# A change to a kernel

A Trainium2 kernel in raw Bass for eight cores. Each change is traced through the code before it is run; then its result is given, and at the end why.

## The inputs

From the reference program:

~~~python
D_MODEL = 1024
BATCH = 8
SEQ = 4096
DEPTH = 4
N_MIXERS = 3
GRID_W = 64
D_FF = 2816
NORM_EPS = 1e-6
POOL_WINDOWS = (2, 4, 8, 16)
N_POOL_GROUPS = 4
POOL_GROUP = D_MODEL // N_POOL_GROUPS
N_FOURIER_GROUPS = 4
FOURIER_GROUP = D_MODEL // N_FOURIER_GROUPS
HEAD_DIM = 128
N_Q_HEADS = D_MODEL // HEAD_DIM
N_KV_HEADS = N_Q_HEADS // 4
Q_PER_KV = N_Q_HEADS // N_KV_HEADS
D_Q = N_Q_HEADS * HEAD_DIM
D_KV = N_KV_HEADS * HEAD_DIM
Q_BLOCK = 128
ROPE_THETA = 10000.0
kernel_name = "hybrid_pool_fourier_gqa_macaron_encoder"
def setup_inputs(seed: int = 0) -> dict:
    key = jax.random.key(seed)
    ks = jax.random.split(key, 24)
    n_pool = len(range(0, DEPTH, N_MIXERS))
    n_fourier = len(range(1, DEPTH, N_MIXERS))
    n_attn = len(range(2, DEPTH, N_MIXERS))
    def nrm(k, shape, fan_in):
        return jax.random.normal(k, shape, jnp.float32) * (fan_in ** -0.5)
    def gain(k, shape):
        return 1.0 + 0.02 * jax.random.normal(k, shape, jnp.float32)
    def small(k, shape):
        return 0.01 * jax.random.normal(k, shape, jnp.float32)
    return {
        'x': jax.random.normal(ks[0], (BATCH, SEQ, D_MODEL), jnp.float32),
        'ffn1_norm': gain(ks[1], (DEPTH, D_MODEL)),
        'ffn1_w_gate': nrm(ks[2], (DEPTH, D_MODEL, D_FF), D_MODEL),
        'ffn1_w_up': nrm(ks[3], (DEPTH, D_MODEL, D_FF), D_MODEL),
        'ffn1_w_down': nrm(ks[4], (DEPTH, D_FF, D_MODEL), D_FF),
        'mixer_norm': gain(ks[5], (DEPTH, D_MODEL)),
        'ffn2_norm': gain(ks[6], (DEPTH, D_MODEL)),
        'ffn2_w_gate': nrm(ks[7], (DEPTH, D_MODEL, D_FF), D_MODEL),
        'ffn2_w_up': nrm(ks[8], (DEPTH, D_MODEL, D_FF), D_MODEL),
        'ffn2_w_down': nrm(ks[9], (DEPTH, D_FF, D_MODEL), D_FF),
        'pool_w': nrm(ks[10], (n_pool, N_POOL_GROUPS, POOL_GROUP, POOL_GROUP), POOL_GROUP),
        'pool_b': small(ks[11], (n_pool, N_POOL_GROUPS, POOL_GROUP)),
        'pool_scale': gain(ks[12], (n_pool, D_MODEL)),
        'fourier_w': nrm(ks[13], (n_fourier, D_MODEL, D_MODEL), D_MODEL),
        'fourier_b': small(ks[14], (n_fourier, D_MODEL)),
        'attn_w_qkv': nrm(ks[15], (n_attn, D_MODEL, D_Q + 2 * D_KV), D_MODEL),
        'attn_q_norm': gain(ks[16], (n_attn, HEAD_DIM)),
        'attn_k_norm': gain(ks[17], (n_attn, HEAD_DIM)),
        'attn_w_o': nrm(ks[18], (n_attn, D_Q, D_MODEL), D_Q),
        'final_norm': gain(ks[19], (D_MODEL,)),
    }
~~~

## The kernel

This version passes the check below. Parts that the changes do not touch are left out, as marked.

~~~python
import numpy as np
import ml_dtypes
from contextlib import ExitStack
import concourse.bass as bass
import concourse.mybir as mybir
from concourse.bass_utils import run_bass_kernel_spmd
F32 = mybir.dt.float32
BF16 = mybir.dt.bfloat16
AF = mybir.ActivationFunctionType
ALU = mybir.AluOpType
D = 1024
S = 4096
NB = 8
DFF = 2816
NJ = DFF // 128
NC = D // 128
DEPTH = 4
EPS = 1e-6
BF16_NP = ml_dtypes.bfloat16
class Buf:
    __slots__ = ("name", "lw", "rd")
    def __init__(self, name):
        self.name = name
        self.lw = None
        self.rd = []
class Op:
    __slots__ = ("eng", "fn", "deps", "signal", "val", "sem", "is_dma")
    def __init__(self, eng, fn):
        self.eng = eng
        self.fn = fn
        self.deps = []
        self.signal = False
        self.val = None
        self.sem = None
        self.is_dma = False
class Rec:
    CE = ("pe", "act", "dve", "pool")
    def __init__(self, nc, es, tag):
        self.nc = nc
        self.es = es
        self.tag = tag
        self.ops = {e: [] for e in ("pe", "act", "dve", "pool", "sp")}
        self.all_sems = []
        self.esem = {e: self._alloc(f"{tag}_s_{e}") for e in self.CE}
        self.dsem = {}
    def _alloc(self, name):
        h = self.nc.alloc_semaphore(name=name)
        self.all_sems.append(h)
        return h
    def _dma_sem(self, name):
        if name not in self.dsem:
            self.dsem[name] = [self._alloc(f"{self.tag}_d_{name}"), 0]
        return self.dsem[name]
# ... lines 54 to 75 left out
    def op(self, eng, fn, reads=(), writes=()):
        o = Op(eng, fn)
        self._hazards(o, reads, writes)
        self.ops[eng].append(o)
        return o
    def dma(self, queue, fn, sem, reads=(), writes=()):
        o = Op(queue, fn)
        o.is_dma = True
        s = self._dma_sem(sem)
        s[1] += 16
        o.sem = s[0]
        o.val = s[1]
        self._hazards(o, reads, writes)
        self.ops[queue].append(o)
        return o
    def emit(self, final_waits=()):
# ... lines 92 to 102 left out
        def run(eng, name, extra=()):
# ... lines 104 to 118 left out
        with nc.Block() as block:
            @block.tensor
            def _(eng):
                run(eng, "pe")
            @block.scalar
            def _(eng):
                run(eng, "act")
            @block.vector
            def _(eng):
                run(eng, "dve")
            @block.gpsimd
            def _(eng):
                run(eng, "pool")
            @block.sync
            def _(eng):
                run(eng, "sp", final_waits)
        nc.all_engine_barrier()
        nc.clear_and_free_semaphores(self.all_sems)
        nc.all_engine_barrier()
def mm_group(R, out_ap, pairs, reads, bank):
    n = len(pairs)
    last = None
    for i, (l, r) in enumerate(pairs):
        def fn(eng, l=l, r=r, i=i):
            return eng.matmul(out_ap, l, r, start=(i == 0), stop=(i == n - 1))
        if i == 0:
            last = R.op("pe", fn, reads=reads, writes=[bank])
        else:
            last = R.op("pe", fn, reads=reads if i == n - 1 else (), writes=[bank])
    return last
class NormCtx:
    def __init__(self, nc, es, tag, nslots=2, W=512, ss=None, ss_b=None):
        self.ns = nslots
        self.W = W
        self.xs = [es.enter_context(nc.sbuf_tensor(f"{tag}_xs{i}", [128, NC, W], F32)) for i in range(nslots)]
        self.xs_b = [Buf(f"xs{i}") for i in range(nslots)]
        self.sq = es.enter_context(nc.sbuf_tensor(f"{tag}_sq", [128, NC, W], BF16))
        self.sq_b = Buf("sq")
        self.ms = [es.enter_context(nc.sbuf_tensor(f"{tag}_ms{i}", [128, W], F32)) for i in range(2)]
        self.ms_b = [Buf(f"ms{i}") for i in range(2)]
        self.ones = es.enter_context(nc.sbuf_tensor(f"{tag}_ones", [128, 128], BF16))
        self.ones_b = Buf("ones")
        if ss is None:
            nb = (W + 511) // 512
            self.ss = es.enter_context(nc.psum_tensor(f"{tag}_ssps", [128, 512 * nb], F32))
# ... lines 164 to 167 left out
def norm_init(R, N):
    R.op("dve", lambda eng: eng.memset(N.ones[:], 1.0), writes=[N.ones_b])
def norm_thunks(R, N, loader, gain_ap, h_out, h_buf, gain_buf, info=None):
# ... lines 171 to 173 left out
    W = N.W
    xs, xb = N.xs[i], N.xs_b[i]
    ms, mb = N.ms[mi], N.ms_b[mi]
    if info is not None:
        info["xs"], info["xb"] = xs, xb
    th = []
    def t_load():
        loader(R, xs, xb, i)
        R.op("act", lambda eng: eng.activation(out=N.sq[:], in_=xs[:], func=AF.Square),
             reads=[xb], writes=[N.sq_b])
    th.append(t_load)
    def t_mm():
        for c0 in range(0, W, 512):
            c1 = min(W, c0 + 512)
            mm_group(R, N.ss[:, c0:c1], [(N.ones[:], N.sq[:, c, c0:c1]) for c in range(NC)],
                     reads=[N.sq_b, N.ones_b], bank=N.ss_b)
# ... lines 190 to 192 left out
        reads=[N.ss_b], writes=[mb]))
# ... lines 194 to 197 left out
        th.append(lambda c=c: R.op("dve", lambda eng: eng.scalar_tensor_tensor(
            out=h_out[:, c, :], in0=xs[:, c, :], scalar=gain_ap[:, c:c + 1], in1=ms[:],
            op0=ALU.mult, op1=ALU.mult),
            reads=[xb, mb, gain_buf], writes=[h_buf]))
    return th
def norm_subtile(R, N, loader, gain_ap, h_out, h_buf, gain_buf):
    info = {}
    for t in norm_thunks(R, N, loader, gain_ap, h_out, h_buf, gain_buf, info):
        t()
    return info["xs"], info["xb"]
def std_loader(src_v, t0):
    def ld(R, xs, xb, i):
        R.dma("sp", lambda eng: eng.dma_start(out=xs[:], in_=src_v[:, :, t0:t0 + 512]),
              f"xs{i}", writes=[xb])
    return ld
def ffn_phase(nc, tag, src, dst, wg, wu, wd, gain, T=1024, final_out=False):
    NS = T // 512
    src_v = src.rearrange("(c p) t -> p c t", p=128)
    dst_v = dst.rearrange("(c p) t -> p c t", p=128)
    with ExitStack() as es:
        R = Rec(nc, es, tag)
        sb = lambda name, shape, dt: es.enter_context(nc.sbuf_tensor(f"{tag}_{name}", shape, dt))
        ps = lambda name: es.enter_context(nc.psum_tensor(f"{tag}_{name}", [128, 512], F32))
        N = NormCtx(nc, es, tag)
        g_sb = sb("gain", [128, NC], F32)
        g_b = Buf("gain")
# ... lines 224 to 227 left out
        NW = 3
# ... lines 229 to 232 left out
        NWD = 2
# ... lines 234 to 237 left out
        NX = 3
        xr = [sb(f"xr{i}", [128, 512], F32) for i in range(NX)]
        xr_b = [Buf(f"xr{i}") for i in range(NX)]
        xo = [sb(f"xo{i}", [128, 512], F32) for i in range(NX)]
# ... lines 242 to 250 left out
        stores = []
# ... lines 252 to 255 left out
        kx = 0
        NST = S // T
        def norm_list(st):
            th = []
            for n in range(NS):
                th += norm_thunks(R, N, std_loader(src_v, st * T + n * 512), g_sb,
                                  hTs[st % 2][:, :, n * 512:(n + 1) * 512], hTs_b[st % 2][n], g_b)
            return th
        for t in norm_list(0):
            t()
        for st in range(NST):
# ... lines 267 to 323 left out
        R.emit(final_waits=list(last.values()))
def final_norm_phase(nc, tag, src, dst, gain):
    src_v = src.rearrange("(c p) t -> p c t", p=128)
    dst_v = dst.rearrange("(c p) t -> p c t", p=128)
    with ExitStack() as es:
        R = Rec(nc, es, tag)
        N = NormCtx(nc, es, tag)
        g_sb = es.enter_context(nc.sbuf_tensor(f"{tag}_gain", [128, NC], F32))
        g_b = Buf("gain")
        ho = [es.enter_context(nc.sbuf_tensor(f"{tag}_ho{i}", [128, NC, 512], F32)) for i in range(2)]
# ... lines 334 to 336 left out
        stores = []
# ... lines 338 to 345 left out
        R.emit(final_waits=list(last.values()))
POOL_W = (2, 4, 8, 16)
def pool_phase(nc, tag, src, dst, wp, bp, sp_, gain, pinv):
    H = 8
    W = 512 + 2 * H
    src_v = src.rearrange("(c p) t -> p c t", p=128)
    dst_v = dst.rearrange("(c p) t -> p c t", p=128)
    with ExitStack() as es:
        R = Rec(nc, es, tag)
        sb = lambda name, shape, dt: es.enter_context(nc.sbuf_tensor(f"{tag}_{name}", shape, dt))
        N = NormCtx(nc, es, tag, W=W)
        g_sb = sb("gain", [128, NC], F32); g_b = Buf("gain")
        b_sb = sb("pb", [128, NC], F32); b_b = Buf("pb")
# ... lines 359 to 363 left out
        NSC = 2
# ... lines 365 to 370 left out
        t1 = [sb(f"t1_{i}", [128, 512], F32) for i in range(2)]
        t1_b = [Buf(f"t1_{i}") for i in range(2)]
        ot = [sb(f"ot{i}", [128, NC, 512], F32) for i in range(2)]
        ot_b = [Buf(f"ot{i}") for i in range(2)]
        yps = [es.enter_context(nc.psum_tensor(f"{tag}_yps{i}", [128, 512], F32)) for i in range(2)]
# ... lines 376 to 385 left out
        stores = []
        ksc = 0
        ky = 0
        NT = S // 512
        for it in range(NT):
            t0 = it * 512
            def loader(R, xs, xb, i, it=it, t0=t0):
                if it == 0:
                    R.op("dve", lambda eng: eng.memset(xs[:, :, 0:H], 0.0), writes=[xb])
                    R.dma("sp", lambda eng: eng.dma_start(out=xs[:, :, H:W], in_=src_v[:, :, 0:512 + H]),
                          f"xs{i}", writes=[xb])
                elif it == NT - 1:
                    R.op("dve", lambda eng: eng.memset(xs[:, :, W - H:W], 0.0), writes=[xb])
                    R.dma("sp", lambda eng: eng.dma_start(out=xs[:, :, 0:W - H], in_=src_v[:, :, t0 - H:S]),
                          f"xs{i}", writes=[xb])
                else:
                    R.dma("sp", lambda eng: eng.dma_start(out=xs[:], in_=src_v[:, :, t0 - H:t0 + 512 + H]),
                          f"xs{i}", writes=[xb])
# ... lines 404 to 458 left out
        R.emit(final_waits=list(last.values()))
def _evac(R, k, out_ap, in_ap, reads, writes):
    if k % 2 == 0:
        R.op("act", lambda eng: eng.activation(out=out_ap, in_=in_ap, func=AF.Copy), reads=reads, writes=writes)
    else:
        R.op("dve", lambda eng: eng.tensor_copy(out=out_ap, in_=in_ap), reads=reads, writes=writes)
def fourier_phase(nc, tag, src, dst, wf, bf, gain, ccsc, cstab, fscr):
    src_v = src.rearrange("(c p) t -> p c t", p=128)
    dst_v = dst.rearrange("(c p) t -> p c t", p=128)
    f_v = fscr.rearrange("(c p) t -> p c t", p=128)
    NSC = S // 128
    with ExitStack() as es0:
        AB = es0.enter_context(nc.sbuf_tensor(f"{tag}_AB", [128, NSC, 4, 512], BF16))
        with ExitStack() as es:
            t1 = tag + "a"
            R = Rec(nc, es, t1)
            sb = lambda name, shape, dt: es.enter_context(nc.sbuf_tensor(f"{t1}_{name}", shape, dt))
            N = NormCtx(nc, es, t1, nslots=1)
            g_sb = sb("gain", [128, NC], F32); g_b = Buf("gain")
# ... lines 478 to 480 left out
            abp = [es.enter_context(nc.psum_tensor(f"{t1}_abp{i}", [128, 512], F32)) for i in range(4)]
# ... lines 482 to 502 left out
        with ExitStack() as es:
            t2 = tag + "b"
            R = Rec(nc, es, t2)
            sb = lambda name, shape, dt: es.enter_context(nc.sbuf_tensor(f"{t2}_{name}", shape, dt))
            NTB = 3
# ... lines 508 to 511 left out
            acc = [es.enter_context(nc.psum_tensor(f"{t2}_acc{i}", [128, 512], F32)) for i in range(8)]
# ... lines 513 to 543 left out
    with ExitStack() as es:
        t3 = tag + "c"
        R = Rec(nc, es, t3)
        sb = lambda name, shape, dt: es.enter_context(nc.sbuf_tensor(f"{t3}_{name}", shape, dt))
# ... lines 548 to 553 left out
        ot = [sb(f"ot{i}", [128, NC, 512], F32) for i in range(2)]
        ot_b = [Buf(f"ot{i}") for i in range(2)]
        zps = [es.enter_context(nc.psum_tensor(f"{t3}_zps{i}", [128, 512], F32)) for i in range(2)]
# ... lines 557 to 560 left out
        stores = []
# ... lines 562 to 581 left out
        R.emit(final_waits=list(last.values()))
HD = 128
NQH = 8
NKVH = 2
def attn_phase(nc, tag, src, dst, wqkv, wo, qkg, gain, rotm, cstab):
    src_v = src.rearrange("(c p) t -> p c t", p=128)
    dst_v = dst.rearrange("(c p) t -> p c t", p=128)
    NT = S // 512
    NKC = S // 128
    class Ctx:
        pass
    def common(R, es, t, need_q):
        C = Ctx()
        sb = lambda name, shape, dt: es.enter_context(nc.sbuf_tensor(f"{t}_{name}", shape, dt))
        ps = lambda name: es.enter_context(nc.psum_tensor(f"{t}_{name}", [128, 512], F32))
        C.sb, C.ps = sb, ps
        C.SS = ps("ss"); C.SS_b = Buf("ss")
        C.N = NormCtx(nc, es, t, nslots=1, ss=C.SS, ss_b=C.SS_b)
        C.A = [ps(f"A{i}") for i in range(2)]; C.A_b = [Buf(f"A{i}") for i in range(2)]
        C.ROT = ps("rot"); C.ROT_b = Buf("rot")
        C.g_sb = sb("gain", [128, NC], F32); C.g_b = Buf("gain")
        C.qkg_sb = sb("qkg", [128, 2], F32); C.qkg_b = Buf("qkg")
        C.rot_sb = sb("rotm", [128, 128], BF16); C.rotm_b = Buf("rotm")
        C.hT = [sb(f"hT{i}", [128, NC, 512], BF16) for i in range(2)]; C.hT_b = [Buf(f"hT{i}") for i in range(2)]
        C.cs = [sb(f"cs{i}", [128, 2, 512], F32) for i in range(2)]; C.cs_b = [Buf(f"cs{i}") for i in range(2)]
        C.sqh = [sb(f"sqh{i}", [128, 512], BF16) for i in range(2)]; C.sqh_b = [Buf(f"sqh{i}") for i in range(2)]
        C.qg = [sb(f"qg{i}", [128, 512], BF16) for i in range(2)]; C.qg_b = [Buf(f"qg{i}") for i in range(2)]
        C.rs = [sb(f"rs{i}", [128, 512], F32) for i in range(2)]; C.rs_b = [Buf(f"rs{i}") for i in range(2)]
        C.ta = [sb(f"ta{i}", [128, 512], F32) for i in range(2)]; C.ta_b = [Buf(f"ta{i}") for i in range(2)]
        C.tb = [sb(f"tb{i}", [128, 512], F32) for i in range(2)]; C.tb_b = [Buf(f"tb{i}") for i in range(2)]
        C.na = 0
        C.nn = 0
        norm_init(R, C.N)
        R.dma("sp", lambda eng: eng.dma_start(out=C.g_sb[:], in_=gain), "c0", writes=[C.g_b])
        R.dma("sp", lambda eng: eng.dma_start(out=C.qkg_sb[:], in_=qkg), "c1", writes=[C.qkg_b])
        R.dma("pool", lambda eng: eng.dma_start(out=C.rot_sb[:], in_=rotm), "c2", writes=[C.rotm_b])
        return C
    def rope_p1(R, C, src_ps, src_b, gcol):
        i = C.nn % 2
        C.nn += 1
        R.op("act", lambda eng: eng.activation(out=C.sqh[i][:], in_=src_ps, func=AF.Square),
             reads=[src_b], writes=[C.sqh_b[i]])
        R.op("act", lambda eng: eng.activation(out=C.qg[i][:], in_=src_ps, func=AF.Identity,
                                               scale=C.qkg_sb[:, gcol:gcol + 1]),
             reads=[src_b, C.qkg_b], writes=[C.qg_b[i]])
        return i
    def rope_p2(R, C, i, is_q, ci, out_ap, out_b):
        N = C.N
        R.op("pe", lambda eng: eng.matmul(C.SS[:], N.ones[:], C.sqh[i][:], start=True, stop=True),
             reads=[C.sqh_b[i], N.ones_b], writes=[C.SS_b])
        R.op("pe", lambda eng: eng.matmul(C.ROT[:], C.rot_sb[:], C.qg[i][:], start=True, stop=True),
             reads=[C.qg_b[i], C.rotm_b], writes=[C.ROT_b])
        a, b = (1.0, HD * EPS) if is_q else (1.0 / HD, EPS)
        R.op("dve", lambda eng: eng.tensor_scalar(out=C.rs[i][:], in0=C.SS[:], scalar1=a, scalar2=b,
                                                  op0=ALU.mult, op1=ALU.add),
             reads=[C.SS_b], writes=[C.rs_b[i]])
        R.op("act", lambda eng: eng.activation(out=C.rs[i][:], in_=C.rs[i][:], func=AF.Sqrt),
             reads=[C.rs_b[i]], writes=[C.rs_b[i]])
        R.op("dve", lambda eng: eng.reciprocal(out=C.rs[i][:], in_=C.rs[i][:]),
             reads=[C.rs_b[i]], writes=[C.rs_b[i]])
        R.op("pool", lambda eng: eng.tensor_tensor(out=C.ta[i][:], in0=C.qg[i][:], in1=C.cs[ci][:, 0, :], op=ALU.mult),
             reads=[C.qg_b[i], C.cs_b[ci]], writes=[C.ta_b[i]])
        R.op("dve", lambda eng: eng.tensor_tensor(out=C.tb[i][:], in0=C.ROT[:], in1=C.cs[ci][:, 1, :], op=ALU.mult),
             reads=[C.ROT_b, C.cs_b[ci]], writes=[C.tb_b[i]])
        R.op("pool", lambda eng: eng.tensor_tensor(out=C.ta[i][:], in0=C.ta[i][:], in1=C.tb[i][:], op=ALU.add),
             reads=[C.ta_b[i], C.tb_b[i]], writes=[C.ta_b[i]])
        R.op("dve", lambda eng: eng.tensor_tensor(out=out_ap, in0=C.ta[i][:], in1=C.rs[i][:], op=ALU.mult),
             reads=[C.ta_b[i], C.rs_b[i]], writes=[out_b])
    def norm_tile_thunks(R, C, it):
        bi = it % 2
        tsl = slice(it * 512, (it + 1) * 512)
        th = [lambda: R.dma("sp", lambda eng: eng.dma_start(out=C.cs[bi][:], in_=cstab[:, :, tsl]),
                            f"cs{bi}", writes=[C.cs_b[bi]])]
        th += norm_thunks(R, C.N, std_loader(src_v, it * 512), C.g_sb, C.hT[bi], C.hT_b[bi], C.g_b)
        return th
    with ExitStack() as es0:
        KT = es0.enter_context(nc.sbuf_tensor(f"{tag}_KT", [128, NKVH, S], BF16))
        V = es0.enter_context(nc.sbuf_tensor(f"{tag}_V", [128, NKC, 256], BF16))
        with ExitStack() as es:
            t = tag + "a"
            R = Rec(nc, es, t)
            C = common(R, es, t, False)
            wkv = C.sb("wkv", [128, NC, 512], BF16); wkv_b = Buf("wkv")
            KT_b = Buf("KT"); V_b = Buf("V")
            for c in range(NC):
                R.dma("pool", lambda eng, c=c: eng.dma_start(out=wkv[:, c, :], in_=wqkv[:, c, 1024:1536]),
                      "c3", writes=[wkv_b])
            for th in norm_tile_thunks(R, C, 0):
                th()
            for it in range(NT):
                bi = it % 2
                tsl = slice(it * 512, (it + 1) * 512)
                if it + 1 < NT:
                    for th in norm_tile_thunks(R, C, it + 1):
                        th()
                hT, hT_b = C.hT[bi], C.hT_b[bi]
                idx = []
                for kvh in range(NKVH):
                    ai = C.na % 2
                    C.na += 1
                    mm_group(R, C.A[ai][:], [(wkv[:, c, kvh * 128:(kvh + 1) * 128], hT[:, c, :]) for c in range(NC)],
                             reads=[wkv_b, hT_b], bank=C.A_b[ai])
                    idx.append(rope_p1(R, C, C.A[ai][:], C.A_b[ai], 1))
                for kvh in range(NKVH):
                    rope_p2(R, C, idx[kvh], False, bi, KT[:, kvh, tsl], KT_b)
                for scl in range(4):
                    ai = C.na % 2
                    C.na += 1
                    mm_group(R, C.A[ai][:, 0:256], [(hT[:, c, scl * 128:(scl + 1) * 128], wkv[:, c, 256:512])
                                                    for c in range(NC)],
                             reads=[wkv_b, hT_b], bank=C.A_b[ai])
                    _evac(R, scl, V[:, it * 4 + scl, :], C.A[ai][:, 0:256], [C.A_b[ai]], [V_b])
            R.emit()
        with ExitStack() as es:
            t = tag + "b"
            R = Rec(nc, es, t)
            C = common(R, es, t, True)
            sb, ps = C.sb, C.ps
            SC = [ps(f"sc{i}") for i in range(2)]; SC_b = [Buf(f"sc{i}") for i in range(2)]
            OACC = ps("oacc"); OACC_b = Buf("oacc")
            DEN = ps("den"); DEN_b = Buf("den")
            wq = sb("wq", [128, NC, 1024], BF16); wq_b = Buf("wq")
            wob = sb("wo", [128, NQH, 1024], BF16); wo_b = Buf("wo")
            QT = [sb(f"QT{i}", [128, NQH, 512], BF16) for i in range(2)]
            QT_b = [[Buf(f"QT{i}_{h}") for h in range(NQH)] for i in range(2)]
            NPT = 4
            PT = [sb(f"PT{i}", [128, 512], BF16) for i in range(NPT)]; PT_b = [Buf(f"PT{i}") for i in range(NPT)]
            oc = [sb(f"oc{i}", [128, 512], F32) for i in range(2)]; oc_b = [Buf(f"oc{i}") for i in range(2)]
            dn = [sb(f"dn{i}", [128, 512], F32) for i in range(2)]; dn_b = [Buf(f"dn{i}") for i in range(2)]
            OT = sb("OT", [128, NQH, 512], BF16); OT_b = [Buf(f"OT{h}") for h in range(NQH)]
            NX = 2
            xr = [sb(f"xr{i}", [128, 512], F32) for i in range(NX)]; xr_b = [Buf(f"xr{i}") for i in range(NX)]
            ot = [sb(f"ot{i}", [128, 512], F32) for i in range(NX)]; ot_b = [Buf(f"ot{i}") for i in range(NX)]
            for c in range(NC):
                R.dma("pool", lambda eng, c=c: eng.dma_start(out=wq[:, c, :], in_=wqkv[:, c, 0:1024]), "c4", writes=[wq_b])
            for c in range(NC):
                R.dma("pool", lambda eng, c=c: eng.dma_start(out=wob[:, c, :], in_=wo[:, c, :]), "c5", writes=[wo_b])
            def prologue_thunks(qt):
                bi = qt % 2
                th = norm_tile_thunks(R, C, qt)
                def pair(hp):
                    idx = []
                    for h in (2 * hp, 2 * hp + 1):
                        ai = C.na % 2
                        C.na += 1
                        mm_group(R, C.A[ai][:], [(wq[:, c, h * 128:(h + 1) * 128], C.hT[bi][:, c, :]) for c in range(NC)],
                                 reads=[wq_b, C.hT_b[bi]], bank=C.A_b[ai])
                        idx.append(rope_p1(R, C, C.A[ai][:], C.A_b[ai], 0))
                    for k, h in enumerate((2 * hp, 2 * hp + 1)):
                        rope_p2(R, C, idx[k], True, bi, QT[bi][:, h, :], QT_b[bi][h])
                for hp in range(NQH // 2):
                    th.append(lambda hp=hp: pair(hp))
                return th
            for th in prologue_thunks(0):
                th()
            stores = []
            kpt = 0
            ksc = 0
            ko = 0
            kx = 0
            for qt in range(NT):
                bi = qt % 2
                pending = prologue_thunks(qt + 1) if qt + 1 < NT else []
                npend = len(pending)
                for h in range(NQH):
                    kvh = h // 4
                    def qk(kc, h=h, kvh=kvh, bi=bi):
                        nonlocal ksc
                        si = ksc % 2
                        ksc += 1
                        R.op("pe", lambda eng, si=si, kc=kc, bi=bi, h=h, kvh=kvh: eng.matmul(
                            SC[si][:], KT[:, kvh, kc * 128:(kc + 1) * 128], QT[bi][:, h, :], start=True, stop=True),
                            reads=[QT_b[bi][h]], writes=[SC_b[si]])
                        return si
                    def ex(si):
                        nonlocal kpt
                        pi_ = kpt % NPT
                        kpt += 1
                        R.op("act", lambda eng, si=si, pi_=pi_: eng.activation(out=PT[pi_][:], in_=SC[si][:], func=AF.Exp),
                             reads=[SC_b[si]], writes=[PT_b[pi_]])
                        return pi_
                    def pv(kc, pi_, kvh=kvh):
                        R.op("pe", lambda eng, kc=kc, pi_=pi_: eng.matmul(
                            OACC[:], V[:, kc, kvh * 128:(kvh + 1) * 128], PT[pi_][:],
                            start=(kc == 0), stop=(kc == NKC - 1)),
                            reads=[PT_b[pi_]], writes=[OACC_b])
                        R.op("pe", lambda eng, kc=kc, pi_=pi_: eng.matmul(
                            DEN[:], C.N.ones[:], PT[pi_][:], start=(kc == 0), stop=(kc == NKC - 1)),
                            reads=[PT_b[pi_]], writes=[DEN_b])
                    s0 = qk(0)
                    p_prev = ex(s0)
                    for kc in range(1, NKC):
                        s1 = qk(kc)
                        pv(kc - 1, p_prev)
                        p_prev = ex(s1)
                        if pending and kc % 2 == 0 and (len(pending) > NQH // 2 or kc == 16):
                            if h < 6:
                                pending.pop(0)()
                    pv(NKC - 1, p_prev)
                    oi = ko % 2
                    ko += 1
                    R.op("act", lambda eng, oi=oi: eng.activation(out=oc[oi][:], in_=OACC[:], func=AF.Copy),
                         reads=[OACC_b], writes=[oc_b[oi]])
                    R.op("dve", lambda eng, oi=oi: eng.tensor_copy(out=dn[oi][:], in_=DEN[:]),
                         reads=[DEN_b], writes=[dn_b[oi]])
                    R.op("dve", lambda eng, oi=oi: eng.reciprocal(out=dn[oi][:], in_=dn[oi][:]),
                         reads=[dn_b[oi]], writes=[dn_b[oi]])
                    R.op("dve", lambda eng, oi=oi, h=h: eng.tensor_tensor(out=OT[:, h, :], in0=oc[oi][:], in1=dn[oi][:],
                                                                         op=ALU.mult),
                         reads=[oc_b[oi], dn_b[oi]], writes=[OT_b[h]])
                while pending:
                    pending.pop(0)()
                for m in range(NC):
                    ai = C.na % 2
                    C.na += 1
                    xi = kx % NX
                    kx += 1
                    t0 = qt * 512
                    R.dma("sp", lambda eng, xi=xi, m=m, t0=t0: eng.dma_start(
                        out=xr[xi][:], in_=src_v[:, m, t0:t0 + 512]), f"xr{xi}", writes=[xr_b[xi]])
                    mm_group(R, C.A[ai][:], [(wob[:, h, m * 128:(m + 1) * 128], OT[:, h, :]) for h in range(NQH)],
                             reads=[wo_b] + OT_b, bank=C.A_b[ai])
                    R.op("dve", lambda eng, ai=ai, xi=xi: eng.tensor_tensor(
                        out=ot[xi][:], in0=C.A[ai][:], in1=xr[xi][:], op=ALU.add),
                        reads=[C.A_b[ai], xr_b[xi]], writes=[ot_b[xi]])
                    stores.append(R.dma("sp", lambda eng, xi=xi, m=m, t0=t0: eng.dma_start(
                        out=dst_v[:, m, t0:t0 + 512], in_=ot[xi][:]), f"ot{xi}", reads=[ot_b[xi]]))
            last = {}
            for o in stores:
                last[id(o.sem)] = o
            R.emit(final_waits=list(last.values()))
def build_program(phases):
    nc = bass.Bass("TRN2", target_bir_lowering=False)
    ext = lambda name, shape: nc.dram_tensor(name, shape, F32, kind="ExternalInput").ap()
    xT = ext("xT", [D, S])
    yT = nc.dram_tensor("yT", [D, S], F32, kind="ExternalOutput").ap()
# ... lines 818 to 832 left out
    wts["f_cstab"] = nc.dram_tensor("f_cstab", [8, 8, 128, 2, 4, 512], BF16, kind="ExternalInput").ap()
    fscr = nc.dram_tensor("f_scr", [D, S], BF16).ap()
    wts["a_wqkv"] = ext("a_wqkv", [128, NC, 1536])
    wts["a_wo"] = ext("a_wo", [128, NQH, 1024])
    wts["a_qkg"] = ext("a_qkg", [128, 2])
    wts["a_rotm"] = ext("a_rotm", [128, 128])
    wts["a_cs"] = ext("a_cs", [128, 2, S])
    ra = nc.dram_tensor("res_a", [D, S], F32).ap()
    rb = nc.dram_tensor("res_b", [D, S], F32).ap()
    bufs = [ra, rb]
    cur = xT
    k = 0
    for pi, ph in enumerate(phases):
        last = pi == len(phases) - 1
        dst = yT if last else bufs[k % 2]
        kind = ph[0]
        tag = f"p{pi}"
        if kind == "ffn":
            _, f, layer = ph
            ffn_phase(nc, tag, cur, dst, wts[f + "_wg"][layer], wts[f + "_wu"][layer],
                      wts[f + "_wd"][layer], wts[f + "_g"][layer])
        elif kind == "pool":
            _, layer, j = ph
            pool_phase(nc, tag, cur, dst, wts["pool_w"][j], wts["pool_b"][j], wts["pool_s"][j],
                       wts["mix_g"][layer], wts["pool_inv"])
        elif kind == "fourier":
            _, layer, j = ph
            fourier_phase(nc, tag, cur, dst, wts["f_w"], wts["f_b"], wts["mix_g"][layer],
                          wts["f_ccsc"], wts["f_cstab"], fscr)
        elif kind == "attn":
            _, layer, j = ph
            attn_phase(nc, tag, cur, dst, wts["a_wqkv"], wts["a_wo"], wts["a_qkg"], wts["mix_g"][layer],
                       wts["a_rotm"], wts["a_cs"])
        elif kind == "final":
            final_norm_phase(nc, tag, cur, dst, wts["fin_g"])
        else:
            raise ValueError(kind)
        cur = dst
        k += 1
    return nc
def _pc(v):
    v = np.asarray(v, np.float32)
    return np.ascontiguousarray(np.swapaxes(v.reshape(v.shape[:-1] + (NC, 128)), -1, -2))
def const_tables():
    t = {}
    pinv = np.zeros((4, 2, 8), np.float32)
    for g, w in enumerate(POOL_W):
        for side in range(2):
            for i in range(8):
                tt = i if side == 0 else S - 8 + i
                lo = max(tt - w // 2, 0)
                hi = min(tt + w // 2, S)
                pinv[g, side, i] = 1.0 / float(hi - lo)
    t["pool_inv"] = np.ascontiguousarray(np.broadcast_to(pinv[None], (128, 4, 2, 8)))
    rows = S // 64
    row = np.repeat(np.arange(rows, dtype=np.float32), 64)
    col = np.tile(np.arange(64, dtype=np.float32), rows)
    inv_freq = (np.float32(10000.0) ** (-np.arange(0, 64, 2, dtype=np.float32) / np.float32(64))).astype(np.float32)
    ang_r = row[:, None] * inv_freq[None, :]
    ang_c = col[:, None] * inv_freq[None, :]
    ang = np.concatenate([ang_r, ang_r, ang_c, ang_c], axis=-1).astype(np.float32)
    t["a_cs"] = np.ascontiguousarray(np.stack([np.cos(ang).T, np.sin(ang).T], axis=1)).astype(np.float32)
    rm = np.zeros((128, 128), np.float32)
    for d in range(128):
        if (d % 64) < 32:
            rm[d + 32, d] = -1.0
        else:
            rm[d - 32, d] = 1.0
    t["a_rotm"] = rm
    ch = np.arange(256, dtype=np.int64)
    ang = 2.0 * np.pi * ((ch[:, None] * ch[None, :]) % 256).astype(np.float64) / 256.0
    cc = np.concatenate([np.cos(ang), -np.sin(ang)], axis=1) / 16.0
    t["f_ccsc"] = np.ascontiguousarray(cc.reshape(2, 128, 512).transpose(1, 0, 2)).astype(np.float32)
    n = np.arange(S, dtype=np.float64)
    ct = (np.cos(2.0 * np.pi * n / S) / 64.0).astype(np.float32)
    st = (np.sin(2.0 * np.pi * n / S) / 64.0).astype(np.float32)
    s_idx = np.arange(S, dtype=np.int64)
    prod = (s_idx[:, None] * s_idx[None, :]) % S
    tab = np.stack([ct[prod], st[prod]], axis=0).astype(BF16_NP)
    tab = tab.reshape(2, 8, 4, 128, 8, 512)
    t["f_cstab"] = np.ascontiguousarray(tab.transpose(4, 1, 3, 0, 2, 5))
    return t
def prep_inputs(inp):
    x = np.asarray(inp["x"], np.float32)
# ... lines 917 to 946 left out
def run_phases(inp, phases):
    nc = build_program(phases)
    maps = prep_inputs(inp)
    res = run_bass_kernel_spmd(nc, maps, core_ids=list(range(NB)))
    out = np.stack([np.ascontiguousarray(r["yT"].T) for r in res.results], axis=0)
    return out
# ... lines 953 to 966 left out
def kernel(**inputs):
    return run_phases(inputs, full_phases()).astype(np.float32)
~~~

## The check

Each version is built for the chip and then run in the instruction-level simulator with its race detector on. The run must end, and the outputs must be finite and agree with the reference within bounds. A version can fail by a data race, a semaphore race, a deadlock, NaN or inf, wrong values, a read of memory that it has not written, or a refusal by the build. The simulator fills memory that was never written with NaN and refuses most reads of bytes that still belong to an earlier tile.

## Change 1, to the kernel above

~~~diff
--- before.py
+++ after.py
@@ -695,63 +695,177 @@
         with ExitStack() as es:
             t = tag + "b"
             R = Rec(nc, es, t)
-            C = common(R, es, t, True)
-            sb, ps = C.sb, C.ps
-            SC = [ps(f"sc{i}") for i in range(2)]; SC_b = [Buf(f"sc{i}") for i in range(2)]
-            OACC = ps("oacc"); OACC_b = Buf("oacc")
-            DEN = ps("den"); DEN_b = Buf("den")
+            sb = lambda name, shape, dt: es.enter_context(nc.sbuf_tensor(f"{t}_{name}", shape, dt))
+            ps = lambda name, w: es.enter_context(nc.psum_tensor(f"{t}_{name}", [128, w], F32))
+            SC = [ps(f"sc{i}", 1024) for i in range(2)]; SC_b = [Buf(f"sc{i}") for i in range(2)]
+            OACC = ps("oacc", 512); OACC_b = Buf("oacc")
+            DEN = ps("den", 512); DEN_b = Buf("den")
+            MB = [ps(f"mb{i}", 512) for i in range(2)]; MB_b = [Buf(f"mb{i}") for i in range(2)]
+            ones = sb("ones", [128, 128], BF16); ones_b = Buf("ones")
+            inv32 = sb("inv32", [128, 128], BF16); inv32_b = Buf("inv32")
+            g_sb = sb("gain", [128, NC], F32); g_b = Buf("gain")
+            qkg_sb = sb("qkg", [128, 2], F32); qkg_b = Buf("qkg")
+            rot_sb = sb("rotm", [128, 128], BF16); rotm_b = Buf("rotm")
+            eps_sb = sb("eps", [128, 2], F32); eps_b = Buf("eps")
             wq = sb("wq", [128, NC, 1024], BF16); wq_b = Buf("wq")
             wob = sb("wo", [128, NQH, 1024], BF16); wo_b = Buf("wo")
+            xs = sb("xs", [128, NC, 512], F32); xs_b = Buf("xs")
+            sq = sb("sq", [128, NC, 512], BF16); sq_b = Buf("sq")
+            ms = sb("ms", [128, 512], F32); ms_b = Buf("ms")
+            hT = [sb(f"hT{i}", [128, NC, 512], BF16) for i in range(2)]; hT_b = [Buf(f"hT{i}") for i in range(2)]
+            cs = [sb(f"cs{i}", [128, 2, 512], F32) for i in range(2)]; cs_b = [Buf(f"cs{i}") for i in range(2)]
             QT = [sb(f"QT{i}", [128, NQH, 512], BF16) for i in range(2)]
             QT_b = [[Buf(f"QT{i}_{h}") for h in range(NQH)] for i in range(2)]
+            OT = [sb(f"OT{i}", [128, NQH, 512], BF16) for i in range(2)]
+            OT_b = [[Buf(f"OT{i}_{h}") for h in range(NQH)] for i in range(2)]
             NPT = 4
-            PT = [sb(f"PT{i}", [128, 512], BF16) for i in range(NPT)]; PT_b = [Buf(f"PT{i}") for i in range(NPT)]
-            oc = [sb(f"oc{i}", [128, 512], F32) for i in range(2)]; oc_b = [Buf(f"oc{i}") for i in range(2)]
-            dn = [sb(f"dn{i}", [128, 512], F32) for i in range(2)]; dn_b = [Buf(f"dn{i}") for i in range(2)]
-            OT = sb("OT", [128, NQH, 512], BF16); OT_b = [Buf(f"OT{h}") for h in range(NQH)]
-            NX = 2
+            PT = [sb(f"PT{i}", [128, 1024], BF16) for i in range(NPT)]; PT_b = [Buf(f"PT{i}") for i in range(NPT)]
+            two = lambda name, dt: ([sb(f"{name}{i}", [128, 512], dt) for i in range(2)], [Buf(f"{name}{i}") for i in range(2)])
+            sqh, sqh_b = two("sqh", BF16)
+            qg, qg_b = two("qg", BF16)
+            rs, rs_b = two("rs", F32)
+            ta, ta_b = two("ta", F32)
+            tb, tb_b = two("tb", F32)
+            oc, oc_b = two("oc", F32)
+            dn, dn_b = two("dn", F32)
+            dh, dh_b = two("dh", BF16)
+            dl, dl_b = two("dl", BF16)
+            NX = 3
             xr = [sb(f"xr{i}", [128, 512], F32) for i in range(NX)]; xr_b = [Buf(f"xr{i}") for i in range(NX)]
-            ot = [sb(f"ot{i}", [128, 512], F32) for i in range(NX)]; ot_b = [Buf(f"ot{i}") for i in range(NX)]
+            R.op("dve", lambda eng: eng.memset(ones[:], 1.0), writes=[ones_b])
+            R.op("dve", lambda eng: eng.memset(inv32[:], 1.0 / 32.0), writes=[inv32_b])
+            R.op("dve", lambda eng: eng.memset(eps_sb[:, 0:1], D * EPS), writes=[eps_b])
+            R.op("dve", lambda eng: eng.memset(eps_sb[:, 1:2], HD * EPS), writes=[eps_b])
+            R.dma("sp", lambda eng: eng.dma_start(out=g_sb[:], in_=gain), "c0", writes=[g_b])
+            R.dma("sp", lambda eng: eng.dma_start(out=qkg_sb[:], in_=qkg), "c1", writes=[qkg_b])
+            R.dma("pool", lambda eng: eng.dma_start(out=rot_sb[:], in_=rotm), "c2", writes=[rotm_b])
+            R.op("dve", lambda eng: eng.tensor_scalar(out=g_sb[:], in0=g_sb[:], scalar1=float(np.sqrt(D)), scalar2=None,
+                                                      op0=ALU.mult), reads=[g_b], writes=[g_b])
             for c in range(NC):
                 R.dma("pool", lambda eng, c=c: eng.dma_start(out=wq[:, c, :], in_=wqkv[:, c, 0:1024]), "c4", writes=[wq_b])
             for c in range(NC):
                 R.dma("pool", lambda eng, c=c: eng.dma_start(out=wob[:, c, :], in_=wo[:, c, :]), "c5", writes=[wo_b])
-            def prologue_thunks(qt):
+            kc_ = {"m": 0, "r": 0, "x": 0}
+            def misc():
+                i = kc_["m"] % 2
+                kc_["m"] += 1
+                return MB[i], MB_b[i]
+            def rstd(ps_ap, ps_b, out_t, out_b, which):
+                R.op("act", lambda eng: eng.activation(out=out_t[:], in_=ps_ap, func=AF.Ln, bias=eps_sb[:, which:which + 1]),
+                     reads=[ps_b, eps_b], writes=[out_b])
+                R.op("act", lambda eng: eng.activation(out=out_t[:], in_=out_t[:], func=AF.Exp, scale=-0.5),
+                     reads=[out_b], writes=[out_b])
+            def prologue(qt):
                 bi = qt % 2
-                th = norm_tile_thunks(R, C, qt)
-                def pair(hp):
-                    idx = []
-                    for h in (2 * hp, 2 * hp + 1):
-                        ai = C.na % 2
-                        C.na += 1
-                        mm_group(R, C.A[ai][:], [(wq[:, c, h * 128:(h + 1) * 128], C.hT[bi][:, c, :]) for c in range(NC)],
-                                 reads=[wq_b, C.hT_b[bi]], bank=C.A_b[ai])
-                        idx.append(rope_p1(R, C, C.A[ai][:], C.A_b[ai], 0))
-                    for k, h in enumerate((2 * hp, 2 * hp + 1)):
-                        rope_p2(R, C, idx[k], True, bi, QT[bi][:, h, :], QT_b[bi][h])
-                for hp in range(NQH // 2):
-                    th.append(lambda hp=hp: pair(hp))
+                tsl = slice(qt * 512, (qt + 1) * 512)
+                th = []
+                def t_load():
+                    R.dma("sp", lambda eng: eng.dma_start(out=xs[:], in_=src_v[:, :, tsl]), "xs", writes=[xs_b])
+                    R.dma("sp", lambda eng: eng.dma_start(out=cs[bi][:], in_=cstab[:, :, tsl]), f"cs{bi}", writes=[cs_b[bi]])
+                    for c in range(0, NC, 2):
+                        R.op("pool", lambda eng, c=c: eng.tensor_tensor(out=sq[:, c:c + 2, :], in0=xs[:, c:c + 2, :],
+                                                                       in1=xs[:, c:c + 2, :], op=ALU.mult),
+                             reads=[xs_b], writes=[sq_b])
+                th.append(t_load)
+                th.append(lambda: None)
+                th.append(lambda: None)
+                def t_ss():
+                    pb, pbb = misc()
+                    mm_group(R, pb[:], [(ones[:], sq[:, c, :]) for c in range(NC)], reads=[sq_b, ones_b], bank=pbb)
+                    rstd(pb[:], pbb, ms, ms_b, 0)
+                    for c in range(NC):
+                        R.op("dve", lambda eng, c=c: eng.scalar_tensor_tensor(
+                            out=hT[bi][:, c, :], in0=xs[:, c, :], scalar=g_sb[:, c:c + 1], in1=ms[:],
+                            op0=ALU.mult, op1=ALU.mult), reads=[xs_b, ms_b, g_b], writes=[hT_b[bi]])
+                th.append(t_ss)
+                th.append(lambda: None)
+                th.append(lambda: None)
+                for h in range(NQH):
+                    st = {}
+                    def t_proj(h=h, st=st):
+                        i = kc_["r"] % 2
+                        kc_["r"] += 1
+                        st["i"] = i
+                        pb, pbb = misc()
+                        mm_group(R, pb[:], [(wq[:, c, h * 128:(h + 1) * 128], hT[bi][:, c, :]) for c in range(NC)],
+                                 reads=[wq_b, hT_b[bi]], bank=pbb)
+                        R.op("act", lambda eng: eng.activation(out=sqh[i][:], in_=pb[:], func=AF.Square),
+                             reads=[pbb], writes=[sqh_b[i]])
+                        R.op("act", lambda eng: eng.activation(out=qg[i][:], in_=pb[:], func=AF.Identity,
+                                                               scale=qkg_sb[:, 0:1]),
+                             reads=[pbb, qkg_b], writes=[qg_b[i]])
+                        R.op("pool", lambda eng: eng.tensor_tensor(out=ta[i][:], in0=qg[i][:], in1=cs[bi][:, 0, :], op=ALU.mult),
+                             reads=[qg_b[i], cs_b[bi]], writes=[ta_b[i]])
+                    def t_rope(h=h, st=st):
+                        i = st["i"]
+                        p1, p1b = misc()
+                        R.op("pe", lambda eng: eng.matmul(p1[:], ones[:], sqh[i][:], start=True, stop=True),
+                             reads=[sqh_b[i], ones_b], writes=[p1b])
+                        p2, p2b = misc()
+                        R.op("pe", lambda eng: eng.matmul(p2[:], rot_sb[:], qg[i][:], start=True, stop=True),
+                             reads=[qg_b[i], rotm_b], writes=[p2b])
+                        rstd(p1[:], p1b, rs[i], rs_b[i], 1)
+                        R.op("dve", lambda eng: eng.tensor_tensor(out=tb[i][:], in0=p2[:], in1=cs[bi][:, 1, :], op=ALU.mult),
+                             reads=[p2b, cs_b[bi]], writes=[tb_b[i]])
+                        R.op("pool", lambda eng: eng.tensor_tensor(out=ta[i][:], in0=ta[i][:], in1=tb[i][:], op=ALU.add),
+                             reads=[ta_b[i], tb_b[i]], writes=[ta_b[i]])
+                        R.op("dve", lambda eng: eng.tensor_tensor(out=QT[bi][:, h, :], in0=ta[i][:], in1=rs[i][:], op=ALU.mult),
+                             reads=[ta_b[i], rs_b[i]], writes=[QT_b[bi][h]])
+                    th.append(t_proj)
+                    th.append(t_rope)
                 return th
-            for th in prologue_thunks(0):
+            stores = []
+            def out_proj(qt):
+                oi = qt % 2
+                t0 = qt * 512
+                def one(m):
+                    pb, pbb = misc()
+                    xi = kc_["x"] % NX
+                    kc_["x"] += 1
+                    R.dma("sp", lambda eng: eng.dma_start(out=xr[xi][:], in_=src_v[:, m, t0:t0 + 512]),
+                          f"xr{xi}", writes=[xr_b[xi]])
+                    mm_group(R, pb[:], [(wob[:, h, m * 128:(m + 1) * 128], OT[oi][:, h, :]) for h in range(NQH)],
+                             reads=[wo_b] + OT_b[oi], bank=pbb)
+                    R.op("dve", lambda eng: eng.tensor_tensor(out=xr[xi][:], in0=pb[:], in1=xr[xi][:], op=ALU.add),
+                         reads=[pbb, xr_b[xi]], writes=[xr_b[xi]])
+                    stores.append(R.dma("sp", lambda eng: eng.dma_start(
+                        out=dst_v[:, m, t0:t0 + 512], in_=xr[xi][:]), f"xo{xi}", reads=[xr_b[xi]]))
+                return [lambda m=m: one(m) for m in range(NC)]
+            def head_end(oi, hi, h):
+                def t1():
+                    R.op("dve", lambda eng: eng.tensor_copy(out=oc[hi][:], in_=OACC[:]), reads=[OACC_b], writes=[oc_b[hi]])
+                    R.op("dve", lambda eng: eng.tensor_copy(out=dh[hi][:], in_=DEN[:]), reads=[DEN_b], writes=[dh_b[hi]])
+                    R.op("dve", lambda eng: eng.tensor_tensor(out=dl[hi][:], in0=DEN[:], in1=dh[hi][:], op=ALU.subtract),
+                         reads=[DEN_b, dh_b[hi]], writes=[dl_b[hi]])
+                def t2():
+                    pb, pbb = misc()
+                    mm_group(R, pb[:], [(inv32[:], dh[hi][:]), (inv32[:], dl[hi][:])],
+                             reads=[inv32_b, dh_b[hi], dl_b[hi]], bank=pbb)
+                    R.op("dve", lambda eng: eng.reciprocal(out=dn[hi][:], in_=pb[:]), reads=[pbb], writes=[dn_b[hi]])
+                    R.op("dve", lambda eng: eng.tensor_tensor(out=OT[oi][:, h, :], in0=oc[hi][:], in1=dn[hi][:], op=ALU.mult),
+                         reads=[oc_b[hi], dn_b[hi]], writes=[OT_b[oi][h]])
+                return t1, t2
+            for th in prologue(0):
                 th()
-            stores = []
+            NP = NKC // 2
+            ksc = 0
             kpt = 0
-            ksc = 0
-            ko = 0
-            kx = 0
+            late = []
             for qt in range(NT):
                 bi = qt % 2
-                pending = prologue_thunks(qt + 1) if qt + 1 < NT else []
-                npend = len(pending)
+                pending = ([lambda: None] * 2 + out_proj(qt - 1) if qt else []) + (prologue(qt + 1) if qt + 1 < NT else [])
+                slot = 0
                 for h in range(NQH):
                     kvh = h // 4
-                    def qk(kc, h=h, kvh=kvh, bi=bi):
+                    def qk(p):
                         nonlocal ksc
                         si = ksc % 2
                         ksc += 1
-                        R.op("pe", lambda eng, si=si, kc=kc, bi=bi, h=h, kvh=kvh: eng.matmul(
-                            SC[si][:], KT[:, kvh, kc * 128:(kc + 1) * 128], QT[bi][:, h, :], start=True, stop=True),
-                            reads=[QT_b[bi][h]], writes=[SC_b[si]])
+                        for e in range(2):
+                            kc = 2 * p + e
+                            R.op("pe", lambda eng, si=si, kc=kc, e=e, h=h, kvh=kvh, bi=bi: eng.matmul(
+                                SC[si][:, e * 512:(e + 1) * 512], KT[:, kvh, kc * 128:(kc + 1) * 128], QT[bi][:, h, :],
+                                start=True, stop=True), reads=[QT_b[bi][h]], writes=[SC_b[si]])
                         return si
                     def ex(si):
                         nonlocal kpt
@@ -760,52 +874,40 @@
                         R.op("act", lambda eng, si=si, pi_=pi_: eng.activation(out=PT[pi_][:], in_=SC[si][:], func=AF.Exp),
                              reads=[SC_b[si]], writes=[PT_b[pi_]])
                         return pi_
-                    def pv(kc, pi_, kvh=kvh):
-                        R.op("pe", lambda eng, kc=kc, pi_=pi_: eng.matmul(
-                            OACC[:], V[:, kc, kvh * 128:(kvh + 1) * 128], PT[pi_][:],
-                            start=(kc == 0), stop=(kc == NKC - 1)),
-                            reads=[PT_b[pi_]], writes=[OACC_b])
-                        R.op("pe", lambda eng, kc=kc, pi_=pi_: eng.matmul(
-                            DEN[:], C.N.ones[:], PT[pi_][:], start=(kc == 0), stop=(kc == NKC - 1)),
-                            reads=[PT_b[pi_]], writes=[DEN_b])
-                    s0 = qk(0)
-                    p_prev = ex(s0)
-                    for kc in range(1, NKC):
-                        s1 = qk(kc)
-                        pv(kc - 1, p_prev)
-                        p_prev = ex(s1)
-                        if pending and kc % 2 == 0 and (len(pending) > NQH // 2 or kc == 16):
-                            if h < 6:
-                                pending.pop(0)()
-                    pv(NKC - 1, p_prev)
-                    oi = ko % 2
-                    ko += 1
-                    R.op("act", lambda eng, oi=oi: eng.activation(out=oc[oi][:], in_=OACC[:], func=AF.Copy),
-                         reads=[OACC_b], writes=[oc_b[oi]])
-                    R.op("dve", lambda eng, oi=oi: eng.tensor_copy(out=dn[oi][:], in_=DEN[:]),
-                         reads=[DEN_b], writes=[dn_b[oi]])
-                    R.op("dve", lambda eng, oi=oi: eng.reciprocal(out=dn[oi][:], in_=dn[oi][:]),
-                         reads=[dn_b[oi]], writes=[dn_b[oi]])
-                    R.op("dve", lambda eng, oi=oi, h=h: eng.tensor_tensor(out=OT[:, h, :], in0=oc[oi][:], in1=dn[oi][:],
-                                                                         op=ALU.mult),
-                         reads=[oc_b[oi], dn_b[oi]], writes=[OT_b[h]])
+                    def pv(p, pi_):
+                        for e in range(2):
+                            kc = 2 * p + e
+                            R.op("pe", lambda eng, kc=kc, pi_=pi_, e=e, kvh=kvh: eng.matmul(
+                                OACC[:], V[:, kc, kvh * 128:(kvh + 1) * 128], PT[pi_][:, e * 512:(e + 1) * 512],
+                                start=(kc == 0), stop=(kc == NKC - 1)),
+                                reads=[PT_b[pi_]], writes=[OACC_b])
+                    def den(p, pa, pb_):
+                        for j, (pi_, e) in enumerate(((pa, 0), (pa, 1), (pb_, 0), (pb_, 1))):
+                            R.op("pe", lambda eng, pi_=pi_, e=e, j=j, p=p: eng.matmul(
+                                DEN[32 * j:32 * j + 32, :], ones[:, 0:32], PT[pi_][:, e * 512:(e + 1) * 512],
+                                start=(p == 1), stop=(p == NP - 1), tile_position=(0, 32 * j)),
+                                reads=[PT_b[pi_], ones_b], writes=[DEN_b])
+                    cur = ex(qk(0))
+                    pis = []
+                    for p in range(NP):
+                        nxt = ex(qk(p + 1)) if p + 1 < NP else None
+                        if p == 0 and late:
+                            late.pop(0)()
+                        pv(p, cur)
+                        pis.append(cur)
+                        if p % 2 == 1:
+                            den(p, pis[p - 1], pis[p])
+                        cur = nxt
+                        if p == 3 and late:
+                            late.pop(0)()
+                        slot += 1
+                        if slot % 3 == 0 and pending and p not in (3,):
+                            pending.pop(0)()
+                    late += head_end(bi, h % 2, h)
                 while pending:
                     pending.pop(0)()
-                for m in range(NC):
-                    ai = C.na % 2
-                    C.na += 1
-                    xi = kx % NX
-                    kx += 1
-                    t0 = qt * 512
-                    R.dma("sp", lambda eng, xi=xi, m=m, t0=t0: eng.dma_start(
-                        out=xr[xi][:], in_=src_v[:, m, t0:t0 + 512]), f"xr{xi}", writes=[xr_b[xi]])
-                    mm_group(R, C.A[ai][:], [(wob[:, h, m * 128:(m + 1) * 128], OT[:, h, :]) for h in range(NQH)],
-                             reads=[wo_b] + OT_b, bank=C.A_b[ai])
-                    R.op("dve", lambda eng, ai=ai, xi=xi: eng.tensor_tensor(
-                        out=ot[xi][:], in0=C.A[ai][:], in1=xr[xi][:], op=ALU.add),
-                        reads=[C.A_b[ai], xr_b[xi]], writes=[ot_b[xi]])
-                    stores.append(R.dma("sp", lambda eng, xi=xi, m=m, t0=t0: eng.dma_start(
-                        out=dst_v[:, m, t0:t0 + 512], in_=ot[xi][:]), f"ot{xi}", reads=[ot_b[xi]]))
+            for th in late + out_proj(NT - 1):
+                th()
             last = {}
             for o in stores:
                 last[id(o.sem)] = o
~~~

### Trace

1. The hunks, in order.
- Hunk 1, allocations: `common` is dropped for phase b. PSUM becomes `SC` 2×[128,1024], `OACC`, `DEN`, and `MB` 2×[128,512]. New SBUF: `inv32`, `eps`, single `xs`/`sq`/`ms`, a second `OT`, `PT` widened to 1024, `dh`/`dl`, and `xr` with NX=3 (`ot` gone).
- Hunk 1, setup: memsets, `g_sb` scaled by sqrt(D), and semaphores c0, c1, c2, c4, c5.
- Hunk 1, thunks: `rstd` by Ln and Exp, `prologue`, `out_proj` (xr, xo semaphores), `head_end`; `qk` becomes a pair.
- Hunk 2: `pv` pair, column-tiled `den`, the `late` and `pending` schedules, and the tail.

2. PSUM space. `SC` 2×2 banks, `OACC` 1, `DEN` 1, `MB` 2: 8 banks of 8. Phase a's stack closes before phase b opens, so the total fits exactly.

3. SBUF per partition. `KT` and `V` take 32768. Constants (ones, inv32, rotm, gain, qkg, eps) take 816. `wq`+`wob` 32768, `xs` 16384, `sq` 8192, `ms` 2048, `hT` 16384, `cs` 8192, `QT` 16384, `OT` 16384, `PT` 8192. `sqh`+`qg` 4096, `rs`+`ta`+`tb` 12288, `oc`+`dn` 8192, `dh`+`dl` 4096, `xr` 6144. The sum is 192,528 + 800 or so: added exactly, 32768+816+32768=66352; +16384+8192+2048=92976; +16384+8192+16384+16384=150320; +8192+4096=162608; +12288+8192+4096+6144=193328+96, that is 193424. About 208 KiB is usable, leaving about 19,400.

4. Do all names have writers before readers? `ones`, `inv32` and both `eps_sb` columns are memset on DVE; `g_sb`, `qkg_sb` and `rot_sb` are loaded. The in-place scaling lists `reads=[g_b], writes=[g_b]`, so it follows c0. No `C.` reference is left in phase b. `KT` and `V` have no Buf here, but phase a's `emit` ends in `nc.all_engine_barrier()`.

5. Norm arithmetic. `rstd` gives exp(-0.5·ln(ss + D·EPS)) = 1/sqrt(ss + D·EPS). Times sqrt(D) in the gain this is 1/sqrt(ss/D + EPS). For q, which=1 gives 1/sqrt(ss + HD·EPS), the same as the old `a, b = (1.0, HD * EPS)`. The sums are positive, so Ln is finite.

6. Score pair. `qk(p)` writes keys 2p and 2p+1 into halves e=0 and e=1, each exactly one 2 KiB bank, so each matmul stays in one bank with start=True. `ex` reads both halves in one activation. The Trainium skill's advanced details page says trn2 can read several PSUM banks in one instruction. Does waiting for only the last writer suffice? The tensor engine page has matmuls completing in program order, so the second implies the first.

7. `PT` rotation, four slots. At p=0: ex(1) goes to slot 1, pv(0) reads slot 0. At p=1: ex(2) goes to slot 2, pv(1), then den(1) reads slots 0 and 1. At p=3: ex(4) reuses slot 0, recorded after den(1), whose reads are listed. At p=15, nxt is None and den(15) reads slots 2 and 3. The next head starts at kpt=16, slot 0, last read by den(13). Slot reuse is therefore recorded after every reader.

8. Denominator. Calls come at p=1,3,…,15; start at 1, stop at NP-1=15. Quadrant j takes one of four 512-column chunks, and its 32 rows all hold that chunk's column sum. Does j=1's start erase j=0? The PSUM page clears bits per bank × written quadrant; outputs `32*j:32*j+32` are separate quadrants. K is 128 and M is 32, so position (0, 32j) matches the operand start partition 0 and output start 32j. All have row tile 0, so the different-row-tile collision does not arise.

9. Recombination. `dh` is DEN in bf16 and `dl` the bf16 remainder. `inv32` times both sums 128 rows/32, giving 32·(q0+q1+q2+q3)/32, the full denominator. 1/32 is exact in bf16. `dl` takes one PSUM and one SBUF tensor, legal on Vector.

10. Is `OACC` overwritten before evacuation? For the next head, `late.pop(0)()` at p=0 records t1 before `pv(0)`, whose start matmul writes `OACC_b`; t1 reads it. `DEN` is next written at p=1, after both DVE reads. `late` holds t1 and t2, popped at p=0 and p=3, hence empty before the next head_end adds two.

11. Could `out_proj(qt-1)` be recorded before head 7's `OT`? That OT write is t2, at p=3 of head 0. Pops come at slot%3==0: slot 3 (p=2) and slot 6 (p=5) are the two empty thunks, and the first projection is slot 9 (p=8). It is after t2, and reads `OT[(qt-1)%2]` while the current tile writes the other one.

12. Does the next prologue finish? Pending is 2+8+22=32 for middle tiles, 22 for qt=0, 10 for qt=7. There are 128 slots, 42 multiples of 3, less p=3 cases at h=2 and 5, giving 40 pops; the `while pending` loop covers any rest. `QT[(qt+1)%2]` is complete before use. The tail runs t1, t2, then out_proj(7), in that order.

13. `MB` rotation. Every thunk records its matmuls and all readers of the bank before returning. In `t_rope`, p1 and p2 are consecutive misc() calls, so different banks. A later misc() on either bank lists the write and meets those readers. Thunks pop between complete `qk`/`pv` groups; MB matmuls inside the open OACC and DEN groups touch other banks.

14. DMA and in-place `xr`. Load on `xr{xi}`, add in place with the same access pattern, store on `xo{xi}`. The load three items later writes `xr_b[xi]`, after that store's read. Each semaphore thus has one transfer in flight. `xs` reloads only after the sq and hT readers. Weight loads on c4 and c5 are the earlier statements.

15. Pool reads only SBUF (`xs`, `qg`, `cs`, `ta`, `tb`). Its ta RAW is elementwise on the same partitions, and listed. The ScalarE Ln→Exp chain on the same tile depends on `_hazards` for same-engine order; that code is left out. The declaration `reads=[out_b], writes=[out_b]` is complete, as for the printed in-place DVE pairs.

16. Deadlock? Every listed dependency points to an earlier recorded operation, and each queue is emitted in record order, so no cycle can form. Lambdas bind loop variables by default or by thunk locals; `late` closures carry their own hi, h, oi.

17. Weighing: no fault was followed to a failure. The riskiest new access is the column-tiled accumulation in `DEN`, closed by the quadrant slices with `tile_position=(0, 32 * j)` and by t1 recorded ahead of the next `start=(p == 1)`. Residual risk is the unseen same-engine handling and builder acceptance of the tiled matmul. The forecast is a pass.

Verdict before the run: it passes the check (chance of passing: 87 in 100).

### Result

The version passed the check.

## Why change 1 passed

A near version read memory that it had not written, or went out of bounds:

~~~text
RuntimeError: Attempt to read data for sbuf tensor p7b_OT0 (id: 229) accessed memory that's potentially conflicting with
  - p6_wd1 (line 219, 
~~~

From that version to this one:

~~~diff
--- before.py
+++ after.py
@@ -854,5 +854,5 @@
             for qt in range(NT):
                 bi = qt % 2
-                pending = (out_proj(qt - 1) if qt else []) + (prologue(qt + 1) if qt + 1 < NT else [])
+                pending = ([lambda: None] * 2 + out_proj(qt - 1) if qt else []) + (prologue(qt + 1) if qt + 1 < NT else [])
                 slot = 0
                 for h in range(NQH):
~~~

The easiest place to break is the last head of a query tile. `late += head_end(bi, h % 2, h)` postpones head 7's write of `OT[oi][:, h, :]` into head 0 of the next tile, where `if p == 3 and late` records it. `out_proj` reads all eight heads. Thunks pop at slots 3, 6 and 9 of head 0, at p=2, 5 and 8. The `[lambda: None] * 2` takes the first two, so the first projection is recorded at p=8, after the write.

The near version lacks that padding. At qt=1 its first projection popped at p=2, one step before p=3, so it read `OT[0][:, 7, :]` before anything in the phase had written it. Its message fits: a read of `p7b_OT0` met bytes conflicting with `p6_wd1`, a tensor of an earlier phase. That head 7 was the slice read is likely, since the message names only the tensors.

The deciding rule comes from the code: `reads=[wo_b] + OT_b[oi]` can order the projection only behind writers already recorded. The message shows the simulator refusing the read that came too early.

On a chip. No chip run of this version is shown, and a pass in the simulator leaves that open.

The trace in hindsight. The forecast was right. Step 11 decided it: empties at p=2 and p=5, first projection at p=8, after the write at p=3; the near run confirms that this order matters.

Step 3 is false where it says "+96, that is 193424": its own terms add up to 193328 bytes. The conclusion on space stands.

Step 17 named the accumulation in `DEN` as riskiest; the near run's failure was in the `OT` order that step 11 had closed. The pass settles, for this check, the doubts on the tiled matmul and on the Ln to Exp chain. Steps 6, 7, 10, 13, 14, 15 and 16 rest partly on `_hazards`, whose body is left out, and on `emit`, which is partly left out.

To carry over. When a change defers a buffer's last write into the next iteration and also queues that buffer's reader there, count the slot at which each is recorded: the reader must come after the write, because hazard tracking by record order cannot see a writer recorded later.
